# A change to a kernel

A Trainium2 kernel in raw Bass. Each change is traced through the code before it is run; then its result is given, and at the end why.

## The inputs

From the reference program:

~~~python
D_MODEL = 1024
BATCH = 1
SEQ = 256
DEPTH = 1
SB_HEADS = 8
SB_HEAD_DIM = 64
MLA_HEADS = 8
QK_NOPE_DIM = 64
QK_ROPE_DIM = 32
V_HEAD_DIM = 64
Q_LORA_RANK = 256
KV_LORA_RANK = 128
SB_WIDTH = SB_HEADS * SB_HEAD_DIM
MLA_WIDTH = MLA_HEADS * V_HEAD_DIM
D_MIX = SB_WIDTH + MLA_WIDTH
IN_COLS = 3 * SB_WIDTH + Q_LORA_RANK + KV_LORA_RANK + QK_ROPE_DIM
D_FF = 2816
CONV_WIDTH = 3
PLE_DIM = 256
Q_BLOCK = 128
ROPE_THETA = 10000.0
NORM_EPS = 1e-6
MAX_POS_OFFSET = 4096
MEM_LEN = 256
HEAD_DIM = 64
NSA_HEADS = 8
NSA_GROUPS = 2
NSA_HPG = NSA_HEADS // NSA_GROUPS
NSA_WIDTH = NSA_HEADS * HEAD_DIM
KV_WIDTH = NSA_GROUPS * HEAD_DIM
CMP_BLOCK = 32
CMP_STRIDE = 16
CMP_HIDDEN = 256
SLC_BLOCK = 64
SLC_TOPK = 16
WINDOW = 512
NSA_Q_BLOCK = 64
FORCE = 1e6
CONV_WIDTH_2 = 512
CONV_KSIZE = 31
MEM_HEADS = 4
MEM_HEAD_DIM = 128
MEM_WIDTH = MEM_HEADS * MEM_HEAD_DIM
N_BRANCH = 3
D_FF_2 = -(-8 * D_MODEL // (3 * 256)) * 256
RMS_EPS = 1e-6
LN_EPS = 1e-5
def setup_inputs(seed=0):
    out = dict(first_inputs(seed))
    for name, value in second_inputs(seed + 1).items():
        if name != "x":
            out[name + "_2"] = value
    return out
def setup_inputs(seed=0):
    import zlib
    import numpy as np
    out = dict(_drawn_inputs(seed))
    spreads = {}
    factors = {'conv_b': 7.264,
     'g_ple_gate': 5.782,
     'b_ple_gate': 8.0,
     'norm_mix_2': 8.0,
     'nsa_qk_norm_2': 8.0,
     'cmp_pos_2': 23.732,
     'conv_b_2': 42.63,
     'conv_ln_g_2': 36.495,
     'conv_ln_b_2': 64.0,
     'norm_mem_2': 8.0,
     'mem_qk_norm_2': 8.0,
     'norm_ffn_2': 6.423}
    for name, (base, spread) in spreads.items():
        noise = np.random.default_rng([zlib.crc32(name.encode()), seed]).standard_normal(out[name].shape)
        drawn = base * np.exp(spread * noise) if base else spread * noise
        out[name] = __import__('jax').numpy.asarray(drawn.astype(out[name].dtype))
    for name, factor in factors.items():
        out[name] = (out[name] * factor).astype(out[name].dtype)
    return out
~~~

## The kernel

This version passes the check below. Parts that the changes do not touch are left out, as marked.

~~~python
import math
from contextlib import ExitStack
import numpy as np
import concourse.bass as bass
from concourse import mybir
F32 = mybir.dt.float32
F32R = mybir.dt.float32r
BF16 = mybir.dt.bfloat16
I32 = mybir.dt.int32
ALU = mybir.AluOpType
ACT = mybir.ActivationFunctionType
AX = mybir.AxisListType
P = 128
S = 256
D = 1024
DC = D // P
QT = S // P
HEADS = 8
DH = 64
ROPE = 32
FF = 2816
FC = FF // P
KSIZE = 31
MEMH = 4
CMP = 15
CSTEP = 16
EPS = 1e-6
LN_EPS = 1e-5
NEG = -1e30
BPT = 8
TILE = BPT * P
NRAW = 3
NSPLIT = 6
NBANK = 3
STAGES = [
# ... lines 36 to 44 left out
FIRST = {}
KC = {}
# ... lines 47 to 50 left out
NTILES = _b // BPT
assert _b % BPT == 0
FILL = {
# ... lines 54 to 59 left out
AFTER = {9: ("ln", "norm"), 10: ("ln", "silu")}
FILL_TURNED = [("brconv", 2)]
FILL_OUT = [("brconv", 3), ("brconv", 4), ("brconv", 5)]
FILL_SPLIT = [("brconv", 6), ("brconv", 7)]
# ... lines 64 to 87 left out
OUTS = outputs()
OUT = {o: i for i, o in enumerate(OUTS)}
TM = {n for n, _, _, o in STAGES if o == "tm"}
BLOCKS = {n: k * m for n, k, m, _ in STAGES}
def last_block(o):
    name, m = o
    if name == "stat" or (name in TM and m == 0):
        return None
    if name in TM:
        return FIRST[name] + BLOCKS[name] - 1
    if name.removesuffix("g") in ("brmem", "brconv"):
        return FIRST[name.removesuffix("g")] + 12 * m + (7 if name.endswith("g") else 11)
    return FIRST[name] + (m + 1) * KC[name] - 1
# ... lines 101 to 106 left out
PLAIN_STATS = ("gk", "gv", "kcT", "vc", "lnmean")
# ... lines 108 to 112 left out
S_USES = ([("sb", u) for u in range(4)] + [("mla", u) for u in range(4)] + [("mem", u) for u in range(2)]
          + [("cmp", u) for u in range(2)] + [("slc", u) for u in range(4)] + [("win", u) for u in range(4)])
T_USES = [("cum", 0)]
# ... lines 116 to 120 left out
O_USES = [("sb", 0), ("mla", 0), ("sb", 1), ("mla", 1), ("sb", 2), ("mla", 2), ("sb", 3), ("mla", 3)]
# ... lines 122 to 127 left out
SU = {u: i for i, u in enumerate(S_USES)}
TU = {u: i for i, u in enumerate(T_USES)}
OU = {u: i for i, u in enumerate(O_USES)}
UNITS = [u for u in S_USES if u[0] != "sb"]
UI = {u: i for i, u in enumerate(UNITS)}
UNITS2 = UNITS[4:]
CONSTS = [
    ("g_pre_mix", 8), ("g_q_lat", 2), ("g_kv_lat", 1), ("g_grp_sb", 4), ("g_grp_mla", 4), ("g_post_mix", 8),
    ("g_pre_ffn", 8), ("conv_w", 3 * 2 * FC), ("conv_b", 2 * FC), ("g_post_ffn", 8), ("g_ple_gate", 8),
    ("b_ple_gate", 8), ("g_post_ple", 8), ("norm_mix_2", 8), ("nsa_qk_norm_2", 4), ("cmp_pos_2", 32),
    ("conv_w_2", 4 * KSIZE), ("conv_b_2", 4), ("conv_ln_g_2", 4), ("conv_ln_b_2", 4), ("norm_mem_2", 8),
    ("mem_qk_norm_2", 2), ("norm_ffn_2", 8), ("freq", 1), ("sign", 1),
]
COL, _c = {}, 0
for _n, _w in CONSTS:
    COL[_n] = _c
    _c += _w
NCONST = _c
MEMK_AT = {2: 0, 4: 1}
MEM_SCALE = P ** -0.5
BIAS_STEP = 6
def bases(pairs):
    out, c = {}, 0
    for name, n in pairs:
        out[name] = c
        c += n
    return out
NORMS = [("h1", 8), ("qlat", 2), ("kvlat", 1), ("mem", 8), ("postmix", 8),
         ("preffn", 8), ("memk0", 1), ("memk1", 1), ("postffn", 8), ("plegate", 8), ("postple", 8), ("mix2", 8), ("ks", 2), ("kw", 2),
         ("q0", 2), ("q1", 2), ("qm0", 2), ("qm1", 2), ("kc", 1), ("lnvar", 4), ("ffn2", 8)]
SQ0 = bases(NORMS)
RT_ORDER = ["h1", "qlat", "kvlat", "mem", "osb", "omla", "postmix", "preffn", "memk0", "memk1", "postffn", "plegate",
            "postple", "mix2", "ks", "kw", "q0", "q1", "qm0", "qm1", "kc", "lnvar", "ffn2"]
RT = {n: i for i, n in enumerate(RT_ORDER)}
TN0 = bases([("h1", 4), ("ql", 1), ("kvl", 1), ("mem", 4), ("xn2", 4)])
SPLITS = [("h1", 8), ("ql", 2), ("kvl", 1), ("mem", 8), ("o", 8), ("ffn", 8), ("a", FC), ("p", 2), ("ph", 8),
          ("xn2", 8), ("bk", 1), ("bv", 1), ("om", 4), ("cv", 4), ("on", 4), ("y", 8), ("hf", 8), ("a2", FC)]
SP0 = bases(SPLITS)
X0 = bases([("postmix", 4), ("postffn", 4), ("postple", 4), ("wout", 8), ("final", 8)])
O_SPLIT = {"osb": SP0["o"], "omla": SP0["o"] + 4, "omem": SP0["om"], "onsa": SP0["on"]}
def program(nc, stream, xT, memT, pT, pos, consts, w2, out):
    ctx = ExitStack()
    with ctx:
        def sb(name, shape, dt=F32):
            return ctx.enter_context(nc.sbuf_tensor(name, shape, dt))
        def sem(name):
            return ctx.enter_context(nc.semaphore(name))
        raw = sb("raw", [P, NRAW, TILE])
        whi = sb("whi", [P, NSPLIT, TILE], F32R)
        wlo = sb("wlo", [P, NSPLIT, TILE], F32R)
        CV = sb("CV", [P, NCONST])
        X = sb("X", [P, DC, S])
        Y = sb("Y", [P, DC, S])
        SQ = sb("SQ", [P, DC, S])
        HA = sb("HA", [P, DC, 2 * S], F32R)
        HB = sb("HB", [P, DC, 2 * S], F32R)
        HL = sb("HL", [P, 4, 2 * S], F32R)
        KMEM = sb("KMEM", [P, MEMH, S])
        VMEM = sb("VMEM", [P, QT, 512])
        RTT = sb("RTT", [P, 2, 2 * S])
        RS = sb("RS", [P, 2 * S])
        RSF = sb("RSF", [P, S])
        ident = sb("ident", [P, P])
        ones = sb("ones", [P, P])
        ones64 = sb("ones64", [P, P])
        lower = sb("lower", [P, P])
        strict = sb("strict", [P, P])
        identb = sb("identb", [P, P], BF16)
        causalb = sb("causalb", [P, P], BF16)
        cmpb = sb("cmpb", [P, QT, CMP], BF16)
        valid = sb("valid", [P, QT])
        eps = sb("eps", [P, 2])
        warmed = sb("warmed", [P, 16])
        hbp = sb("hbp", [P, 8])
        negstrict = sb("negstrict", [P, P])
        mx = sb("mx", [P, 2, 8])
        sums = sb("sums", [P, 2, 8])
        rsum = sb("rsum", [P, 2, 8])
        ssq = sb("ssq", [P, 2, QT])
        srt = sb("srt", [P, 2, QT])
        rst = sb("rst", [P, 2, QT])
        def region(*tensors):
            with ExitStack() as stack:
                return [stack.enter_context(nc.sbuf_tensor(n, s, d)) for n, s, d in tensors]
        (EE,) = region(("EE", [P, DC, S], F32))
        ACTS, UU, YC, G1, PX = region(("ACTS", [P, FC, 2 * S], F32R), ("UU", [P, 2, 2, S], F32), ("YC", [P, 2, 2, S], F32), ("G1", [P, 2, 2, S], F32),
                                  ("PX", [P, 2, S], F32))
        (COS, SIN, QS, KS1, VS1, QM, KM, VM, Z, OMLA, E0) = region(
            ("COS", [P, S], F32), ("SIN", [P, S], F32), ("QS", [P, 4, S], F32), ("KS1", [P, 4, S], F32),
# ... lines 217 to 226 left out
            ("OMEM", [P, QT, 512], F32), ("TH", [P, 2, S], F32), ("W2", [P, 384], F32))
        PROD = ctx.enter_context(nc.psum_tensor("PROD", [P, NBANK, 512], F32))
        SC = ctx.enter_context(nc.psum_tensor("SC", [P, 1024], F32))
        TP = ctx.enter_context(nc.psum_tensor("TP", [P, 1024], F32))
        OP = ctx.enter_context(nc.psum_tensor("OP", [P, 512], F32))
        PR1 = Y[:, :, :].rearrange("p c s -> p (c s)").rearrange("p (b n) -> p b n", b=2)
        MEMX = E0[:, :, :].rearrange("p h n -> p (h n)")[:, 0:DC * S].rearrange("p (c s) -> p c s", c=DC)
        OSB = QS[:, :, :].rearrange("p c s -> p (c s)").rearrange("p (q n) -> p q n", q=QT)
        S2 = CW[:, 0:4 * S].rearrange("p (m g s) -> p m g s", m=2, g=2)
        TB = CW[:, 4 * S:4 * S + 64 * CMP].rearrange("p (m c n) -> p m c n", m=2, c=16)
        TG = CW[:, :].rearrange("p (m s) -> p m s", m=8)
        KSQ = Y[:, :, :].rearrange("p c s -> p (c s)")
        PT = SQ[:, 4:8, :].rearrange("p c s -> p (c s)")
        consts_in = sem("consts_in")
        x_in = [sem(f"x_in{i}") for i in range(2)]
        mem_in = sem("mem_in")
        p_in = sem("p_in")
        pos_in = sem("pos_in")
        raw_in = [sem(f"raw_in{i}") for i in range(NRAW)]
        masks = sem("masks")
        hi_done = sem("hi_done")
        lo_vector = sem("lo_vector")
        lo_pool = sem("lo_pool")
        w_used = sem("w_used")
        y_done = sem("y_done")
        y_free = [sem(f"y_free{i}") for i in range(NBANK)]
        sq_ready = sem("sq_ready")
        rt_ready = sem("rt_ready")
        rs_ready = sem("rs_ready")
        tn_ready = sem("tn_ready")
        a_hi = sem("a_hi")
        a_lo = sem("a_lo")
        x_ready = sem("x_ready")
        angles = sem("angles")
        sincos = sem("sincos")
        s_ready = sem("s_ready")
        sb_z = sem("sb_z")
        sb_e = sem("sb_e")
        sb_l = sem("sb_l")
        sb_sp = sem("sb_sp")
        sb_arg = sem("sb_arg")
        sb_a = sem("sb_a")
        mx_ready = sem("mx_ready")
        p_ready = sem("p_ready")
        t_ready = sem("t_ready")
        t_free = sem("t_free")
        o_ready = sem("o_ready")
        o_free = sem("o_free")
        o_normed = sem("o_normed")
        conv0 = sem("conv0")
        gelu_done = sem("gelu_done")
        act_out = sem("act_out")
        conv_done = sem("conv_done")
        gate_tanh = sem("gate_tanh")
        gated = sem("gated")
# ... lines 282 to 302 left out
        pchain = sem("pchain")
        stored = sem("stored")
        def split_wait(eng, n):
            if n % 3 == 2:
                eng.wait_ge(lo_vector, n // 3 + 1)
            else:
                eng.wait_ge(lo_pool, n - n // 3 + 1)
        def product(o):
            return PROD[:, OUT[o] % NBANK, :]
        def wait_product(eng, o):
            last = last_block(o)
            if last is not None and last % BPT == BPT - 1:
                eng.wait_ge(w_used, last // BPT + 1)
            else:
                eng.wait_ge(y_done, Y_COUNT[o])
        def free(o):
            return y_free[OUT[o] % NBANK]
        def wait_freed(eng, o):
            if o in FREE_COUNT:
                eng.wait_ge(y_free[OUT[o] % NBANK], FREE_COUNT[o])
            else:
                eng.wait_ge(rt_ready, RT[o[1]] + 1)
        def wait_turned(eng, use):
            if use[0] in O_SPLIT:
                eng.wait_ge(a_lo, O_SPLIT[use[0]] + 4)
            else:
                eng.wait_ge(t_free, T_COUNT[use])
        def end_tile(o):
            last = last_block(o)
            return -1 if last is None else (last + 1) // BPT - 1
        def unit_shape(unit):
            kind, u = unit
            if kind == "mem":
                return 4, S, QT, u, 0
            if kind == "cmp":
                return HEADS, CMP, 1, u, 0
            return 4, P * (u // 2 + 1), u // 2 + 1, u // 2, 4 * (u % 2)
        def score_at(kind, j):
            if kind in ("mla", "mem"):
                return j * S
            return j % 2 * 512 + j // 2 * (CMP if kind == "cmp" else S)
        block = ctx.enter_context(nc.Block())
        @block.sync
        def _(sp):
            sp.dma_start(Y[:, 1, :].bitcast(I32), pos).then_inc(pos_in, 16)
            sp.dma_start(CV[:, :], consts).then_inc(consts_in, 16)
            for i in range(2):
                sp.dma_start(X[:, 4 * i:4 * i + 4, :], xT[:, 4 * i:4 * i + 4, :]).then_inc(x_in[i], 16)
            for n in range(NTILES):
                if n >= NRAW:
                    split_wait(sp, n - NRAW)
                sp.dma_start(raw[:, n % NRAW, :], stream[n]).then_inc(raw_in[n % NRAW], 16)
                if n == 6:
                    sp.dma_start(MEMX, memT).then_inc(mem_in, 16)
                if n == FIRST["up"] // BPT + NSPLIT + NRAW + 2:
                    sp.dma_start(PX[:, :, :], pT).then_inc(p_in, 16)
                if n == FIRST["kv2"] // BPT + NSPLIT + NRAW + 2:
                    sp.dma_start(W2[:, :], w2).then_inc(w2_in, 16)
            for m in range(8):
                wait_freed(sp, ("down2", m))
                sp.dma_start(out[:, m, :], X[:, m, :]).then_inc(stored, 16)
            sp.wait_ge(stored, 8 * 16)
        @block.gpsimd
        def _(pool):
            fills = [(ident, 0.0), (ones, 1.0), (ones64, 0.0), (lower, 1.0), (strict, 1.0), (negstrict, 0.0),
                     (causalb, 0.0), (cmpb, 0.0), (valid, 1.0)]
            for t, value in fills:
                nc.gpsimd.memset(t[:], value).then_inc(pchain, 1)
            nc.gpsimd.memset(eps[:, 0:1], EPS).then_inc(pchain, 1)
            nc.gpsimd.memset(eps[:, 1:2], LN_EPS).then_inc(pchain, 1)
            pool.wait_ge(pchain, 11)
            nc.gpsimd.memset(ones64[0:64, 0:64], 1.0).then_inc(pchain, 1)
            nc.gpsimd.memset(ones64[64:128, 64:128], 1.0).then_inc(pchain, 1)
            pool.wait_ge(pchain, 13)
            def select(t, op, fill, base, pattern, mult):
                nc.gpsimd.affine_select(out=t, in_=t, compare_op=op, fill=fill, base=base, pattern=pattern,
                                        channel_multiplier=mult).then_inc(pchain, 1)
            select(ident[:, :], ALU.not_equal, 1.0, 0, [[-1, P]], 1)
            select(lower[:, :], ALU.is_ge, 0.0, 0, [[-1, P]], 1)
            select(strict[:, :], ALU.is_gt, 0.0, 0, [[1, P]], -1)
            select(negstrict[:, :], ALU.is_gt, NEG, 0, [[1, P]], -1)
            select(causalb[:, :], ALU.is_ge, NEG, 0, [[-1, P]], 1)
            for qt in range(QT):
                select(cmpb[:, qt, :], ALU.is_ge, NEG, qt * P - 31, [[-CSTEP, CMP]], 1)
            select(valid[:, 0:1], ALU.is_ge, 0.0, -31, [[0, 1]], 1)
            pool.wait_ge(pchain, 21)
            nc.gpsimd.tensor_copy(identb[:, :], ident[:, :]).then_inc(masks, 1)
            for n in range(NTILES):
                if n % 3 == 2:
                    continue
                pool.wait_ge(hi_done, n + 1)
                nc.gpsimd.tensor_tensor(wlo[:, n % NSPLIT, :], raw[:, n % NRAW, :],
                                        whi[:, n % NSPLIT, :].bitcast(F32), ALU.subtract).then_inc(lo_pool, 1)
        @block.tensor
        def _(pe):
            def begin(o):
                if OUT[o] >= NBANK:
                    wait_freed(pe, OUTS[OUT[o] - NBANK])
                return product(o)
            def blk3(dst, b, hi, lo, start, stop, ends):
                n, i = divmod(b, BPT)
                if i == 0:
                    split_wait(pe, n)
                wh = whi[:, n % NSPLIT, i * P:(i + 1) * P]
                wl = wlo[:, n % NSPLIT, i * P:(i + 1) * P]
                nc.tensor.matmul(dst, wh, hi, start=start, stop=False, skip_group_check=True)
                nc.tensor.matmul(dst, wl, hi, start=False, stop=False, skip_group_check=True)
                last = nc.tensor.matmul(dst, wh, lo, start=False, stop=stop, skip_group_check=True)
                if i == BPT - 1:
                    last.then_inc(w_used, 1)
                elif ends:
                    last.then_inc(y_done, 1)
            def fm(stage, m, H, need=None, base=0):
                k = KC[stage]
                dst = begin((stage, m))[:, 0:S]
                for c in range(k):
                    if need is not None:
                        pe.wait_ge(a_lo, need + c + 1)
                    blk3(dst, FIRST[stage] + m * k + c, H[:, base + c, 0:S], H[:, base + c, S:2 * S],
                         c == 0, c == k - 1, c == k - 1)
            def tm(stage, cols, H, need=None, base=0, ks=None):
                m = BLOCKS[stage] // KC[stage]
                ks = range(KC[stage]) if ks is None else ks
                if ks[0] == 0:
                    begin((stage, 0)), begin((stage, 1))
                for c in ks:
                    if need is not None:
                        pe.wait_ge(a_lo, need + c + 1)
                    b = FIRST[stage] + c * m
                    end = b + m
                    while b < end:
                        n, i = divmod(b, BPT)
                        if i == 0:
                            split_wait(pe, n)
                        run = min(end - b, BPT - i)
                        at = (b - FIRST[stage] - c * m) * P
                        w = min(run * P, cols - at)
                        wh = whi[:, n % NSPLIT, i * P:i * P + w]
                        wl = wlo[:, n % NSPLIT, i * P:i * P + w]
                        for qt in range(QT):
                            dst = product((stage, qt))[:, at:at + w]
                            hi = H[:, base + c, qt * P:(qt + 1) * P]
                            lo = H[:, base + c, S + qt * P:S + (qt + 1) * P]
                            end_all = c == KC[stage] - 1 and b + run == end
                            nc.tensor.matmul(dst, hi, wh, start=c == 0 and at == 0, stop=False, skip_group_check=True)
                            nc.tensor.matmul(dst, hi, wl, start=False, stop=False, skip_group_check=True)
                            last = nc.tensor.matmul(dst, lo, wh, start=False, stop=end_all, skip_group_check=True)
                            if qt == 0 and end_all:
                                last.then_inc(y_done, 1)
                        if i + run == BPT:
                            last.then_inc(w_used, 1)
                        b += run
            def stat(name, chunks, mat=ones, wide=False):
                dst = begin(("stat", name))
                if wide:
                    pe.wait_ge(sq_ready, SQ0[name] + dict(NORMS)[name])
                    nc.tensor.matmul(dst, mat[:, :], chunks, start=True, stop=True).then_inc(y_done, 1)
                    return
                for i in range(len(chunks)):
                    pe.wait_ge(sq_ready, SQ0[name] + i + 1)
                    w = 2 * CMP if name == "kc" else S
                    last = nc.tensor.matmul(dst[:, 0:w], mat[:, :], chunks[i][:, 0:w], start=i == 0,
                                            stop=i == len(chunks) - 1)
                last.then_inc(y_done, 1)
            def s_begin(use):
                i = SU[use]
                if i:
                    kind, u = S_USES[i - 1]
                    if kind == "sb":
                        pe.wait_ge(sb_z, u + 1)
                    else:
                        pe.wait_ge(p_ready, UI[(kind, u)] + 1)
            def t_begin(use):
                if TU[use]:
                    wait_turned(pe, T_USES[TU[use] - 1])
            def o_begin(use):
                if OU[use]:
                    pe.wait_ge(o_free, OU[use])
            def sb_scores(u):
                s_begin(("sb", u))
                for j in range(2):
                    at = slice(64 * j, 64 * j + 64)
                    nc.tensor.matmul(SC[:, 512 * j:512 * j + S], KS1[at, u, 0:P], QS[at, u, :],
                                     start=True, stop=True, skip_group_check=True)
                    last = nc.tensor.matmul(SC[:, 512 * j + S:512 * j + 384], KS1[at, u, P:S], QS[at, u, P:S],
                                            start=True, stop=True, skip_group_check=True)
                last.then_inc(s_ready, 1)
            def sb_cum(u):
                pe.wait_ge(sb_sp, u + 1)
                t_begin(("cum", u))
                for j in range(2):
                    c, h = 512 * j, 2 * u + j
                    nc.tensor.matmul(TP[:, c:c + S], lower[:, :], E0[:, h, 0:S], start=True, stop=False,
                                     skip_group_check=True)
                    nc.tensor.matmul(TP[:, c + P:c + S], ones[:, :], E0[:, h, S:384], start=False, stop=True,
                                     skip_group_check=True)
                    last = nc.tensor.matmul(TP[:, c + S:c + 384], lower[:, :], E0[:, h, S:384], start=True, stop=True,
                                            skip_group_check=True)
                last.then_inc(t_ready, 1)
            def sb_pv(u):
                pe.wait_ge(sb_a, u + 1)
                o_begin(("sb", u))
                for j in range(2):
# ... lines 506 to 540 left out
            def turn(unit, PR):
                nh, kw, nkb, qt, h0 = unit_shape(unit)
                pe.wait_ge(p_ready, UI[unit] + 1)
                t_begin(unit)
                b = UI[unit] % 2
                for j in range(nh):
                    for kb in range(nkb):
                        w = min(P, kw)
                        i = j * nkb + kb
                        last = nc.tensor.transpose(TP[0:w, i * P:(i + 1) * P],
                                                   PR[:, b, j * kw + kb * P:j * kw + kb * P + w], ident[:, :])
                last.then_inc(t_ready, 1)
            def pv(unit):
                kind, u = unit
                nh, kw, nkb, qt, h0 = unit_shape(unit)
                wait_turned(pe, unit)
                o_begin(unit)
                w = min(P, kw)
# ... lines 559 to 575 left out
            def turn_out(use, src, ready, count):
                pe.wait_ge(ready, count)
                t_begin(use)
                for c in range(4):
                    for qt in range(QT):
                        last = nc.tensor.transpose(TP[:, c * S + qt * P:c * S + (qt + 1) * P],
                                                   src[:, qt, c * P:(c + 1) * P], ident[:, :])
                last.then_inc(t_ready, 1)
            pe.wait_ge(masks, 1)
            stat("h1", [SQ[:, c, :] for c in range(8)])
            for m in range(4):
# ... lines 587 to 597 left out
            for m in range(8):
                fm("qup", m, HL, SP0["ql"] if m == 0 else None)
                if m == 1:
                    wait_freed(pe, ("sbk", 3))
                if m % 2:
                    sb_scores(m // 2)
# ... lines 604 to 606 left out
            for u in range(4):
# ... lines 608 to 611 left out
                else:
                    wait_freed(pe, ("vup", 1))
                scores(("mla", u))
                if u:
# ... lines 616 to 646 left out
            def pair(i):
                return SQ[:, 2 * i:2 * i + 2, :].rearrange("p c s -> p (c s)")
# ... lines 649 to 665 left out
            def turn_hidden(kv):
                wait_freed(pe, (("cmpk", "cmpv")[kv], 1))
                dst = begin(("stat", ("gk", "gv")[kv]))
                for k in range(2):
                    last = nc.tensor.transpose(dst[:, k * 2 * CMP:(k + 1) * 2 * CMP],
                                               GT[0:2 * CMP, kv, k * P:(k + 1) * P],
                                               ident[0:2 * CMP, 0:2 * CMP])
                last.then_inc(y_done, 1)
            for name, kv in (("cmpk", 0), ("cmpv", 1)):
                dst = begin((name, 1))[0:2 * CMP, 0:S]
                pe.wait_ge(a_lo, SP0["bk"] + kv + 1)
                for c in range(16):
                    n, i = divmod(FIRST[name] + 2 * c, BPT)
                    if i == 0:
                        split_wait(pe, n)
                    wh, wl = whi[:, n % NSPLIT, i * P:(i + 2) * P], wlo[:, n % NSPLIT, i * P:(i + 2) * P]
                    hi, lo = BS[:, kv, 0, c, :], BS[:, kv, 1, c, :]
# ... lines 683 to 687 left out
                    elif c == 15:
                        last.then_inc(y_done, 1)
                fm(("gnsa", "gnsb")[kv], 0, HA)
                turn_hidden(kv)
            def fill(item):
                name, m = item
                if name == "stat":
                    if m == "kcT":
                        pe.wait_ge(w2_in, 16)
                        wait_freed(pe, ("stat", "gk"))
                        dst = begin(item)
                        for k in range(2):
                            last = nc.tensor.matmul(dst[:, 0:2 * CMP], W2[:, k * P:(k + 1) * P], G2[:, 0, k, :],
                                                    start=k == 0, stop=k == 1)
                        last.then_inc(y_done, 1)
                    elif m == "vc":
                        wait_freed(pe, ("stat", "gv"))
                        dst = begin(item)
                        for g in range(2):
                            for k in range(2):
                                last = nc.tensor.matmul(dst[0:CMP, g * DH:(g + 1) * DH],
                                                        G2[:, 1, k, g * CMP:(g + 1) * CMP],
                                                        W2[:, 2 * P + k * DH:2 * P + (k + 1) * DH], start=k == 0,
                                                        stop=k == 1, skip_group_check=True)
                        last.then_inc(y_done, 1)
                    elif m == "kc":
                        stat("kc", [SQ[:, 3, :]], ones64)
                    elif m == "lnmean":
                        pe.wait_ge(ln_biased, 4)
                        dst = begin(item)
                        for c in range(4):
                            last = nc.tensor.matmul(dst[:, 0:S], ones[:, :], CY[:, c, :], start=c == 0, stop=c == 3)
                        last.then_inc(y_done, 1)
                    else:
                        stat("lnvar", [SQ[:, c, :] for c in range(4)])
# ... lines 723 to 732 left out
                for c in range(4):
                    if m == 0:
                        pe.wait_ge(a_lo, SP0[split] + c + 1)
                    blk3(dst, b + 8 + c, H[:, base + c, 0:S], H[:, base + c, S:2 * S], c == 0, c == 3, c == 3)
            pe.wait_ge(qm_normed, 2)
            for i, unit in enumerate(UNITS2):
                if i == 2:
                    pe.wait_ge(attn_in, 1)
                scores(unit)
                if i:
# ... lines 743 to 766 left out
        def _(act):
            done = {"hi": 0, "links": 0, "warm": 0}
            def link(ins):
                done["links"] += 1
                ins.then_inc(schain, 1)
                act.wait_ge(schain, done["links"])
            def weights(upto):
                while done["hi"] < min(upto, NTILES):
                    n = done["hi"]
                    act.wait_ge(raw_in[n % NRAW], 16 * (n // NRAW + 1))
                    if n >= NSPLIT:
                        act.wait_ge(w_used, n - NSPLIT + 1)
                    nc.scalar.activation(whi[:, n % NSPLIT, :], raw[:, n % NRAW, :], ACT.Copy).then_inc(hi_done, 1)
                    done["hi"] += 1
            def ahead(o):
                weights(end_tile(o) + 1 + NSPLIT)
            def warm(function):
                nc.scalar.activation(warmed[:, done["warm"]:done["warm"] + 1], eps[:, 0:1], function)
                done["warm"] += 1
            def squares(name, c, src, at=None):
                nc.scalar.activation(SQ[:, c if at is None else at, :], src, ACT.Square).then_inc(sq_ready, 1)
            def root(name, features, width=S, which=0):
                wait_product(act, ("stat", name))
                if RT[name] >= 2:
                    act.wait_ge(rs_ready, RT[name] - 1)
                nc.scalar.activation(RTT[:, RT[name] % 2, 0:width], product(("stat", name))[:, 0:width], ACT.Sqrt,
                                     bias=eps[:, which:which + 1], scale=1.0 / features).then_inc(rt_ready, 1)
            def high(H, c, src, gain=1.0):
                nc.scalar.activation(H[:, c, 0:S], src, ACT.Copy, scale=gain).then_inc(a_hi, 1)
            def normed_high(H, name, chunks, gain, base=0):
                for c in range(chunks):
                    if c % 2 == 0:
                        act.wait_ge(tn_ready, TN0[name] + c // 2 + 1)
                    high(H, base + c, SQ[:, base + c, :], CV[:, COL[gain] + c:COL[gain] + c + 1])
            def out_block(o, m, gain=None):
                wait_product(act, o)
                src = product(o)[:, 0:S]
                squares(None, m, src)
                scale = 1.0 if gain is None else CV[:, COL[gain] + m:COL[gain] + m + 1]
                nc.scalar.activation(Y[:, m, :], src, ACT.Copy, scale=scale).then_inc(free(o), 1)
                ahead(o)
# ... lines 808 to 821 left out
            def token_root(name, i, src):
                for qt in range(QT):
                    nc.scalar.activation(E0[:, 4:6, 0:S], src[:, qt, :].rearrange("p (c s) -> p c s", c=2), ACT.Square,
                                         accum_out=ssq[:, i, qt:qt + 1]).then_inc(schain, 1)
                    done["links"] += 1
                    act.wait_ge(schain, done["links"])
                nc.scalar.activation(srt[:, i, :], ssq[:, i, :], ACT.Sqrt, bias=eps[:, 0:1],
                                     scale=1.0 / 512).then_inc(rt_ready, 1)
            def turned_high(H, use, gain, base):
                act.wait_ge(t_ready, TU[use] + 1)
                for c in range(4):
                    g = 1.0 if gain is None else CV[:, COL[gain] + c:COL[gain] + c + 1]
                    high(H, base + c, TP[:, c * S:(c + 1) * S], g)
# ... lines 835 to 857 left out
            def copy_out(o, dst, width=S, scale=1.0):
                wait_product(act, o)
                nc.scalar.activation(dst, product(o)[:, 0:width], ACT.Copy, scale=scale).then_inc(free(o), 1)
                ahead(o)
# ... lines 862 to 882 left out
            def sb_exp(u):
                act.wait_ge(sb_z, u + 1)
                e = E0[:, 2 * u:2 * u + 2, :]
                link(nc.scalar.activation(e, Z[:, 2 * u:2 * u + 2, :], ACT.Abs))
                nc.scalar.activation(e, e, ACT.Exp, scale=-1.0).then_inc(sb_e, 1)
# ... lines 888 to 921 left out
            for c in range(0, 8, 2):
                copy_out(("memk", c // 2), KMEM[:, c // 2, :])
                act.wait_ge(x_ready, X0["postmix"] + c // 2 + 1)
                for k in range(c, c + 2):
                    squares("preffn", k, X[:, k, :])
                    high(HA, k, X[:, k, :], CV[:, COL["g_pre_ffn"] + k:COL["g_pre_ffn"] + k + 1])
            root("preffn", D)
            for i in range(2):
                nc.scalar.activation(KSQ[:, 2 * S * i:2 * S * (i + 1)],
                                     KMEM[:, 2 * i:2 * i + 2, :].rearrange("p c s -> p (c s)"),
                                     ACT.Square).then_inc(sq_ready, 1)
            def conv_first(j, g):
                o = ("up", 2 * j + g)
                wait_freed(act, o)
                if j >= 2:
                    act.wait_ge(act_out, j - 1)
                ch = g * FC + j
                nc.scalar.activation(YC[:, j % 2, g, :], UU[:, j % 2, g, :], ACT.Identity,
                                     scale=CV[:, COL["conv_w"] + 2 * 2 * FC + ch:COL["conv_w"] + 2 * 2 * FC + ch + 1],
                                     bias=CV[:, COL["conv_b"] + ch:COL["conv_b"] + ch + 1]).then_inc(conv0, 1)
                ahead(o)
# ... lines 943 to 969 left out
            for c in range(8):
                if c % 2 == 0:
                    act.wait_ge(x_ready, X0["postffn"] + c // 2 + 1)
                squares("plegate", c, X[:, c, :])
                high(HA, c, X[:, c, :], CV[:, COL["g_ple_gate"] + c:COL["g_ple_gate"] + c + 1])
# ... lines 975 to 994 left out
            for c in range(8):
                if c % 2 == 0:
                    act.wait_ge(x_ready, X0["postple"] + c // 2 + 1)
                squares("mix2", c, X[:, c, :])
                if c in (3, 7):
# ... lines 1000 to 1024 left out
            def head_block(o, dst, at):
                wait_product(act, o)
                src = product(o)[:, 0:S]
                squares(None, at, src)
                nc.scalar.activation(dst, src, ACT.Copy).then_inc(free(o), 1)
                ahead(o)
# ... lines 1031 to 1056 left out
            def nsa_gate(o, m):
                wait_product(act, o)
                nc.scalar.activation(TG[:, m, :], product(o)[:, 0:S], ACT.Tanh, scale=0.5).then_inc(free(o), 1)
                ahead(o)
# ... lines 1061 to 1072 left out
            def fill(item):
                name, m = item
                if item == ("stat", "kcT"):
                    wait_product(act, item)
                    src = product(item)[:, 0:2 * CMP]
                    nc.scalar.activation(SQ[:, 3, 0:2 * CMP], src, ACT.Square).then_inc(sq_ready, 1)
                    nc.scalar.activation(KCD[:, :], src, ACT.Copy).then_inc(free(item), 1)
                    return
# ... lines 1081 to 1176 left out
        def _(dve):
            done = {"lo": 2, "links": 0}
            def link(ins):
                done["links"] += 1
                ins.then_inc(vchain, 1)
                dve.wait_ge(vchain, done["links"])
            def weights(upto):
                while done["lo"] < min(upto, NTILES):
                    n = done["lo"]
                    dve.wait_ge(hi_done, n + 1)
                    nc.vector.tensor_tensor(wlo[:, n % NSPLIT, :], raw[:, n % NRAW, :],
                                            whi[:, n % NSPLIT, :].bitcast(F32), ALU.subtract).then_inc(lo_vector, 1)
                    done["lo"] += 3
            def ahead(o):
                weights(end_tile(o) + 1 + NSPLIT)
            def inverse_root(name, width=S, dst=RS):
                dve.wait_ge(rt_ready, RT[name] + 1)
                nc.vector.reciprocal(dst[:, 0:width], RTT[:, RT[name] % 2, 0:width]).then_inc(rs_ready, 1)
                dve.wait_ge(rs_ready, RT[name] + 1)
            def rs2():
                return RS[:, 0:S].unsqueeze(1).to_broadcast((P, 2, S))
            def scaled(name, src, chunks, base=0):
                if SP0[name]:
                    dve.wait_ge(a_lo, SP0[name])
                for c in range(0, chunks, 2):
                    n = min(2, chunks - c)
                    o, i = SQ[:, base + c:base + c + n, :], src[:, c:c + n, :]
                    r = rs2() if n == 2 else RS[:, 0:S].unsqueeze(1)
                    nc.vector.tensor_tensor(o, i, r, ALU.mult).then_inc(tn_ready, 1)
                dve.wait_ge(tn_ready, TN0[name] + (chunks + 1) // 2)
            def low(H, name, c, src, gain=1.0, base=0, extra=0):
                dve.wait_ge(a_hi, SP0[name] + c + 1)
                nc.vector.scalar_tensor_tensor(out=H[:, base + c, S:2 * S], in0=src, scalar=gain,
                                               in1=H[:, base + c, 0:S].bitcast(F32), op0=ALU.mult,
                                               op1=ALU.subtract).then_inc(a_lo, 1)
            def normed_low(H, name, tn, chunks, gain, base=0):
                for c in range(chunks):
                    low(H, name, c, SQ[:, base + c, :], CV[:, COL[gain] + c:COL[gain] + c + 1], base)
            def copy_out(o, dst, width=S):
                wait_product(dve, o)
                nc.vector.tensor_copy(dst, product(o)[:, 0:width]).then_inc(free(o), 1)
                ahead(o)
            def rope(src, dst, par):
                t1, t2 = Y[64:96, 2 * par, :], Y[64:96, 2 * par + 1, :]
                nc.vector.tensor_tensor(t1, src[64:96, 0:S], COS[64:96, :], ALU.mult).then_inc(vchain, 1)
                last = nc.vector.tensor_tensor(t2, src[96:128, 0:S], SIN[96:128, :], ALU.mult)
                done["links"] += 1
                link(last)
                return nc.vector.tensor_tensor(dst, t1, t2, ALU.add)
# ... lines 1226 to 1241 left out
            def take_turned(unit):
                nh, kw, nkb, qt, h0 = unit_shape(unit)
                dve.wait_ge(t_ready, TU[unit] + 1)
                if UI[unit]:
                    dve.wait_ge(o_ready, OU[UNITS[UI[unit] - 1]] + 1)
                w = min(P, kw)
                n = nh * nkb * P
                nc.vector.tensor_copy(PT[0:w, 0:n], TP[0:w, 0:n]).then_inc(t_free, 1)
            def take_out(unit, dst, dv):
                nh, kw, nkb, qt, h0 = unit_shape(unit)
                b = UI[unit] % 2
                dve.wait_ge(p_ready, UI[unit] + 1)
                link(nc.vector.reciprocal(rsum[:, b, 0:nh], sums[:, b, 0:nh]))
                dve.wait_ge(o_ready, OU[unit] + 1)
                nc.vector.tensor_tensor(dst[:, qt, h0 * dv:(h0 + nh) * dv].rearrange("p (h d) -> p h d", h=nh),
                                        OP[:, 0:nh * dv].rearrange("p (h d) -> p h d", h=nh),
                                        rsum[:, b, 0:nh].unsqueeze(2).to_broadcast((P, nh, dv)),
                                        ALU.mult).then_inc(o_free, 1)
            def residual(name, gain=None, split=None):
                for c in range(0, 8, 2):
# ... lines 1262 to 1269 left out
                    nc.vector.tensor_tensor(X[:, c:c + 2, :], X[:, c:c + 2, :], SQ[:, c:c + 2, :],
                                            ALU.add).then_inc(x_ready, 1)
                    if split and c:
                        x_low(*split, (c - 2, c - 1))
                if split:
                    x_low(*split, (6, 7))
            def x_low(name, gain, chunks):
                for k in chunks:
                    low(HA, name, k, X[:, k, :], CV[:, COL[gain] + k:COL[gain] + k + 1])
# ... lines 1279 to 1363 left out
            def head_norm(name, dst, gain, g=None):
                inverse_root(name, 2 * S)
                for i in range(2):
                    last = nc.vector.scalar_tensor_tensor(out=dst[i], in0=dst[i], scalar=gain,
                                                          in1=RS[:, i * S:(i + 1) * S], op0=ALU.mult, op1=ALU.mult)
                link(last)
            scale_mla = (DH + ROPE) ** -0.5
            def take_sb(u):
                dve.wait_ge(o_ready, OU[("sb", u)] + 1)
                nc.vector.tensor_copy(OSB[:, :, u * P:(u + 1) * P],
                                      OP[:, 0:S].rearrange("p (q d) -> p q d", q=2)).then_inc(o_free, 1)
# ... lines 1375 to 1393 left out
            def token_norm(name, i, dst):
                dve.wait_ge(rt_ready, RT[name] + 1)
                nc.vector.reciprocal(rst[:, i, :], srt[:, i, :]).then_inc(rs_ready, 1)
                dve.wait_ge(rs_ready, RT[name] + 1)
                for qt in range(QT):
                    nc.vector.tensor_scalar(dst[:, qt, :], dst[:, qt, :], rst[:, i, qt:qt + 1], None,
                                            ALU.mult).then_inc(o_normed, 1)
            def turned_low(H, use, name, gain, base, c0=0):
                for c in range(4):
                    g = 1.0 if gain is None else CV[:, COL[gain] + c:COL[gain] + c + 1]
                    dve.wait_ge(a_hi, SP0[name] + c0 + c // 2 * 2 + 2)
                    nc.vector.scalar_tensor_tensor(out=H[:, base + c, S:2 * S], in0=TP[:, c * S:(c + 1) * S],
                                                   scalar=g, in1=H[:, base + c, 0:S].bitcast(F32), op0=ALU.mult,
                                                   op1=ALU.subtract).then_inc(a_lo, 1)
# ... lines 1408 to 1420 left out
            def up_scaled(j, g):
                o = ("up", 2 * j + g)
                wait_product(dve, o)
                nc.vector.tensor_tensor(UU[:, j % 2, g, :], product(o)[:, 0:S], RSF[:, :], ALU.mult).then_inc(
                    free(o), 1)
                ahead(o)
# ... lines 1427 to 1747 left out
def rows_to_partitions(v):
    return v.reshape(-1, P).T
def fm_blocks(w):
    k, m = w.shape
    return w.reshape(k // P, P, m // P, P).transpose(1, 2, 0, 3).reshape(P, -1)
def tm_blocks(w):
    k, m = w.shape
    return w.reshape(k // P, P, m).transpose(1, 0, 2).reshape(P, -1)
def swapped(w):
    return np.concatenate([w[:, ROPE // 2:ROPE], w[:, :ROPE // 2]], axis=1)
def padded(w, m):
    return np.concatenate([w, np.zeros((w.shape[0], m - w.shape[1]), w.dtype)], axis=1)
# ... lines 1760 to 1762 left out
    sb = HEADS * DH
# ... lines 1764 to 1777 left out
    def pairs(g, u):
        return np.stack([g.reshape(D, FC, P), u.reshape(D, FC, P)], axis=2).reshape(D, -1)
# ... lines 1780 to 1815 left out
    def features(x):
        return np.ascontiguousarray(x.reshape(S, -1, P).transpose(2, 1, 0))
# ... lines 1818 to 1839 left out
def kernel(**inputs):
    import concourse.bacc as bacc
    from concourse.bass_utils import run_bass_kernel_spmd
    nc = bacc.Bacc("TRN2", target_bir_lowering=False, num_devices=1)
    arrays = lay_out(inputs)
    aps = [nc.dram_tensor(n, v.shape, mybir.dt.from_np(v.dtype), kind="ExternalInput").ap() for n, v in arrays.items()]
    out = nc.dram_tensor("out", (P, DC, S), F32, kind="ExternalOutput").ap()
    program(nc, *aps, out)
    got = run_bass_kernel_spmd(nc, [arrays], core_ids=[0]).results[0]["out"]
    return np.asarray(got).transpose(2, 1, 0).reshape(1, S, D)
~~~

## The check

Each version is built for the chip and then run in the instruction-level simulator with its race detector on. The run must end, and the outputs must be finite and agree with the reference within bounds. A version can fail by a data race, a semaphore race, a deadlock, NaN or inf, wrong values, a read of memory that it has not written, or a refusal by the build. The simulator fills memory that was never written with NaN and refuses most reads of bytes that still belong to an earlier tile.

## Change 1, to the kernel above

~~~diff
--- before.py
+++ after.py
@@ -159,6 +159,7 @@
 RT_ORDER = ["h1", "qlat", "kvlat", "mem", "osb", "omla", "postmix", "preffn", "memk0", "memk1", "postffn", "plegate",
             "postple", "mix2", "ks", "kw", "q0", "q1", "qm0", "qm1", "kc", "lnvar", "ffn2"]
 RT = {n: i for i, n in enumerate(RT_ORDER)}
+SUMMED = ("postmix", "postffn", "postple", "ffn2")
 TN0 = bases([("h1", 4), ("ql", 1), ("kvl", 1), ("mem", 4), ("xn2", 4)])
 SPLITS = [("h1", 8), ("ql", 2), ("kvl", 1), ("mem", 8), ("o", 8), ("ffn", 8), ("a", FC), ("p", 2), ("ph", 8),
           ("xn2", 8), ("bk", 1), ("bv", 1), ("om", 4), ("cv", 4), ("on", 4), ("y", 8), ("hf", 8), ("a2", FC)]
@@ -186,6 +187,7 @@
         VMEM = sb("VMEM", [P, QT, 512])
         RTT = sb("RTT", [P, 2, 2 * S])
         RS = sb("RS", [P, 2 * S])
+        SQA = sb("SQA", [P, S])
         RSF = sb("RSF", [P, S])
         ident = sb("ident", [P, P])
         ones = sb("ones", [P, P])
@@ -251,6 +253,7 @@
         y_done = sem("y_done")
         y_free = [sem(f"y_free{i}") for i in range(NBANK)]
         sq_ready = sem("sq_ready")
+        sum_ready = sem("sum_ready")
         rt_ready = sem("rt_ready")
         rs_ready = sem("rs_ready")
         tn_ready = sem("tn_ready")
@@ -387,12 +390,45 @@
             select(valid[:, 0:1], ALU.is_ge, 0.0, -31, [[0, 1]], 1)
             pool.wait_ge(pchain, 21)
             nc.gpsimd.tensor_copy(identb[:, :], ident[:, :]).then_inc(masks, 1)
-            for n in range(NTILES):
-                if n % 3 == 2:
-                    continue
-                pool.wait_ge(hi_done, n + 1)
-                nc.gpsimd.tensor_tensor(wlo[:, n % NSPLIT, :], raw[:, n % NRAW, :],
-                                        whi[:, n % NSPLIT, :].bitcast(F32), ALU.subtract).then_inc(lo_pool, 1)
+            done = {"lo": 0, "links": 21, "sums": 0}
+            def weights(upto):
+                while done["lo"] < min(upto, NTILES):
+                    n = done["lo"]
+                    done["lo"] += 1
+                    if n % 3 != 2:
+                        pool.wait_ge(hi_done, n + 1)
+                        nc.gpsimd.tensor_tensor(wlo[:, n % NSPLIT, :], raw[:, n % NRAW, :],
+                                                whi[:, n % NSPLIT, :].bitcast(F32), ALU.subtract).then_inc(lo_pool, 1)
+            def ahead(o):
+                weights(end_tile(o) + 1 + NSPLIT)
+            def add_square(name, c):
+                pool.wait_ge(sq_ready, SQ0[name] + c + 1)
+                if c == 0:
+                    return
+                if c == 1 and done["sums"]:
+                    pool.wait_ge(rt_ready, RT[SUMMED[done["sums"] - 1]] + 1)
+                if c > 1:
+                    pool.wait_ge(pchain, done["links"])
+                ins = nc.gpsimd.tensor_tensor(SQA[:, :], SQ[:, 0, :] if c == 1 else SQA[:, :], SQ[:, c, :], ALU.add)
+                if c == 7:
+                    done["sums"] += 1
+                    ins.then_inc(sum_ready, 1)
+                else:
+                    done["links"] += 1
+                    ins.then_inc(pchain, 1)
+            for stage, name in (("wo", "postmix"), ("down", "postffn")):
+                for m in range(8):
+                    add_square(name, m)
+                    ahead((stage, m))
+            for m in range(9):
+                if m < 8:
+                    ahead(("gate", m))
+                if m:
+                    add_square("postple", m - 1)
+            for m in range(8):
+                add_square("ffn2", m)
+                ahead(("wout", m))
+            weights(NTILES)
         @block.tensor
         def _(pe):
             def begin(o):
@@ -454,6 +490,10 @@
                         b += run
             def stat(name, chunks, mat=ones, wide=False):
                 dst = begin(("stat", name))
+                if name in SUMMED:
+                    pe.wait_ge(sum_ready, SUMMED.index(name) + 1)
+                    nc.tensor.matmul(dst[:, 0:S], mat[:, :], SQA[:, :], start=True, stop=True).then_inc(y_done, 1)
+                    return
                 if wide:
                     pe.wait_ge(sq_ready, SQ0[name] + dict(NORMS)[name])
                     nc.tensor.matmul(dst, mat[:, :], chunks, start=True, stop=True).then_inc(y_done, 1)
~~~

### Trace

1. The diff, hunk by hunk.
 - `SUMMED`: a Python tuple of four norm names.
 - `SQA`: a new SBUF tensor `[P, S]` F32, 1024 bytes per partition.
 - `sum_ready`: a new semaphore.
 - Pool block: the free-running split loop over `NTILES` becomes `weights(upto)`, `ahead(o)` and `add_square(name, c)`, called in an order tied to stages wo, down, gate and wout. It touches `SQ`, `SQA`, `raw`, `whi`, `wlo`, `sq_ready`, `sum_ready`, `rt_ready`, `pchain`, `hi_done` and `lo_pool`.
 - `stat`: for a name in `SUMMED`, it waits on `sum_ready` and issues one matmul from `SQA` into columns 0 to S of the product bank.

2. Constants. `SQ0` runs h1 = 0, qlat = 8, kvlat = 10, mem = 11, postmix = 19. `NORMS` places postmix after h1 (8), qlat (2), kvlat (1) and mem (8), and 8+2+1+8 = 19. `RT` has postmix = 6. `SUMMED.index` gives 0, 1, 2, 3 for the four names, so the thresholds on `sum_ready` are 1, 2, 3, 4, and each norm makes one increment at c = 7.

3. Space. The printed always-live tensors in bytes per partition are: raw, whi and wlo 12288+24576+24576 = 61440; CV 443 columns = 1772; X, Y and SQ 24576; HA and HB 32768; HL 8192; KMEM, VMEM and RTT 12288; RS 2048; RSF 1024; six F32 squares 3072; two BF16 squares 512; small tensors about 412. These come to about 148104. The ACTS region adds 45056+3*4096+2048 = 59392, for 207496, and `SQA` raises it to 208520. The Trainium skill gives about 208 KiB usable on trn2, so this region fits with about 4,300 bytes spare. The region starting at `COS` is partly left out and its total cannot be formed; nothing is claimed about it.

4. New operands. `nc.gpsimd.tensor_tensor(SQA[:, :], SQ[:, 0, :] ..., SQ[:, c, :], ALU.add)` has only SBUF operands, which Pool may use. The matmul takes `mat` and `SQA` as F32 from SBUF and writes 256 columns in one bank. Both are legal. `SQA` is first written at c = 1 from `SQ[:, 0, :]` and `SQ[:, 1, :]`, before any read of `SQA`, so no unwritten bytes are read there.

5. The `pchain` counts. `done["links"]` starts at 21. Before this block there are 9 memsets, 2 for `eps` and 2 for `ones64` (13), then 5 selects, 2 for `cmpb` and 1 for `valid`, which is 21. The `tensor_copy` into `identb` increments `masks`. In a norm, c = 1 brings links to 22, and c = 2 waits for 22. The count closes, and each read-after-write on `SQA` waits for its producer.

6. First trips of the new Pool program. After the definitions, the first executable call is in `for stage, name in (("wo", "postmix"), ...)`, with m = 0: `add_square(name, m)` and only then `ahead((stage, m))`. The first instruction of `add_square("postmix", 0)` is `pool.wait_ge(sq_ready, SQ0[name] + c + 1)`, that is `sq_ready >= 20`. At c = 0 it then returns, and `ahead(("wo", 0))` is the first place where `weights` can run. At the wait, `done["lo"]` is 0: Pool has split no tile and `lo_pool` is 0. In the old code the loop reached n = 0 immediately, waiting only for `hi_done >= 1`.

7. Question: can `sq_ready` reach 20 with `lo_pool` at 0? Its increments come from ScalarE squares. The h1 squares need only X and give 8. The next norms, qlat and kvlat, are norms of projected latents, whose products come from PE. The mem squares need `MEMX`. The last required one is postmix's first, a square of a wo product; the new Pool loop itself pairs postmix with stage wo. Each source is tested in turn.

8. PE side. The first stream block is b = 0: n = 0, i = 0, so `blk3` (or `tm`) calls `split_wait(pe, 0)`. With 0 % 3 == 0 this is `eng.wait_ge(lo_pool, 0 - 0 + 1)`, that is `lo_pool >= 1`. The only increments of `lo_pool` are `.then_inc(lo_pool, 1)` inside Pool's `weights`. The vector engine's `done = {"lo": 2, ...}` with `done["lo"] += 3` splits tiles 2, 5, 8 and so on, and increments `lo_vector`, so it cannot supply tile 0. PE therefore executes no weight block, and no projected product exists.

9. DMA side, for the mem squares. In the sync block, tiles 0, 1 and 2 are sent freely. At n = 3, `split_wait(sp, n - NRAW)` is `split_wait(sp, 0)`, again `lo_pool >= 1`. SP stops there. `sp.dma_start(MEMX, memT)` is issued only after n == 6, so `MEMX` is never loaded and `mem_in` stays 0. The mem squares cannot properly be made either.

10. ScalarE side. `weights` there can make `whi` for tiles 0 to 2, raising `hi_done` to 3, and tile 3 waits for `raw_in[0] >= 32`, which SP never issues. `hi_done >= 1` would satisfy Pool's tile 0 split, but Pool is not at that wait; it is parked at `sq_ready >= 20`. Some ScalarE lines are left out, but any weight-dependent square needs a product that step 8 excludes, and the norms independent of weights supply 8. A wo product square in particular can never come.

11. The cycle is therefore: Pool waits for `sq_ready >= 20`; the twentieth square needs a wo product; PE waits for `lo_pool >= 1`; that increment is later in Pool's own program order. No other engine raises `lo_pool`, and raw Bass inserts nothing to move the split earlier. The wait is on every schedule, not a timing matter.

12. A correction to the wording of step 6: an initial `weights` is not merely late by a few tiles. `ahead` would reach far enough once called, because its bound covers all tiles below wo's end, but no call to it precedes the wait. `weights(NTILES)` stands last and is of no help.

13. Remaining places, briefly. Reuse of `SQA`: at c = 1 of a later norm, Pool waits for `rt_ready` of the previous summed root, which ScalarE raises after PE's product from `SQA`, so the overwrite follows that read. The new Pool reads of `SQ` beside later writers of the same chunks depend partly on `residual`, which is left out, so they stay open. They lie far past the stall and cannot be met first.

14. Weighing. The certain fault is the first wait of Pool's new code, reached before any weight tile is split; after a few start-up instructions PE, SP and Pool all stand still. Space in the partly hidden region and later `SQ` ordering remain possible but unshown, and only a build refusal could come earlier. The forecast is that the run does not end: a deadlock around `lo_pool` and `sq_ready`.

Verdict before the run: it deadlocks (chance of passing: 3 in 100).

### Result

The version deadlocked.

~~~text
DeadlockException: Deadlock detected!
simulate(): machine quiescent with 45 timeline(s) still parked — deadlock:
  core 0 I-10140: parked on SemWait { wait: SyncWait { sync_type: semaphore, id: 110, ant_name: Some("hi_done"), wait_mode: sem_ge_imm, wait_value: Some(6), wait_reg: None }, receive_overhead_ns: 7 }
  core 0 I-1058: parked on SemWait { wait: SyncWait { sync_type: semaphore, id: 112, ant_name: Some("lo_pool"), wait_mode: sem_ge_imm, wait_value: Some(1), wait_reg: None }, receive_overhead_ns: 29 }
~~~

## Trying a fix

Step 11 found this cycle. `lo_pool` ≥ 1 is `split_wait` for tile 0; `hi_done` ≥ 6 is VectorE's tile 5. Pool's `sq_ready` ≥ 20 is not among the two printed of 45 waits. Pool must split earlier tiles before each norm, including `postffn` and `ffn2`, which repeat the slip.

~~~diff
--- before.py
+++ after.py
@@ -418,4 +418,5 @@
                     ins.then_inc(pchain, 1)
             for stage, name in (("wo", "postmix"), ("down", "postffn")):
+                weights(FIRST[stage] // BPT + NSPLIT)
                 for m in range(8):
                     add_square(name, m)
@@ -426,4 +427,5 @@
                 if m:
                     add_square("postple", m - 1)
+            weights(FIRST["wout"] // BPT + NSPLIT)
             for m in range(8):
                 add_square("ffn2", m)
~~~

Before each first square, Pool now splits six tiles from the stage's first tile on, enough for block 0: `down` spans at most four. ScalarE can make those high parts without Pool's sum, since the stage itself consumes them. The gate loop already calls `ahead` first. The build passed, so space is settled. Left-out ScalarE order around `gate` and `wout`, and `SQ` reuse the deadlock hid, remain the risk; a pass is likelier. Chance of passing: 77 in 100.

The patched version passed the check.

The run confirms the patch as a whole: the cycle is gone and nothing hidden behind it fails the check; it was not run on a chip. It cures the fault and keeps the summed squares on Pool, giving up no part of the change. No run tested the two call sites alone, so the need for those before `postffn` and `ffn2` rests on the code. "`down` spans at most four" rests on `KC`, which is left out. Of the six tiles, Pool splits four, since its `weights` passes over the two with `n % 3 == 2`, which VectorE splits; the call also splits Pool's share of every earlier tile still due. That the stage consumes the tiles is not what lets ScalarE make their high parts: its `w_used` wait for the last of the six asks only for tiles before the stage's first tile.

## Why change 1 failed

The rule comes from the code: an engine runs its queue in order, so a wait placed ahead of an increment must not need that increment, through however many engines. Before the change Pool's split loop waited on `hi_done` alone, so no wait on a norm stood ahead of a split in Pool's own order.

A chip would hang too; the Trainium skill on debugging hangs lists an unsatisfiable set of semaphore waits as a cause.

The trace in hindsight. The forecast was right, and by the real cause; steps 6 to 8 decided it. The recounted sums agree: 20, 21 links, 148104, 208520 and about 4,300 spare.

Step 5 is false in "In a norm, c = 1 brings links to 22": that holds for postmix only; the next norm starts at 27 and reaches 28. Step 12 is likely false in "covers all tiles below wo's end": the first call's bound is six tiles past wo block 0, and with eight input chunks that is at least one tile short. `KC` and `FIRST` are left out there.

The trace did not name the later stalls at down and ffn2. Steps 10 and 13 rested partly on left-out lines. The failing run leaves the later `SQ` order unsettled; the patched version, with the same reads, passed with the race detector on.

To carry over. When a free-running producer loop is merged with waits on another chain, check that every item of that loop on which the first new wait depends, through any engine, is produced earlier in that engine's program order, and repeat this for each later new wait.
